# A change to a kernel

A Trainium2 kernel in raw Bass. Each change is traced through the code before it is run; then its result is given, and at the end why.

## The inputs

From the reference program:

~~~python
D_MODEL = 1024
BATCH = 1
SEQ = 512
DEPTH = 1
CHUNK = 64
Q_BLOCK = 128
FOX_HEADS = 8
FOX_HEAD_DIM = 64
FOX_WIDTH = FOX_HEADS * FOX_HEAD_DIM
DIFF_HEADS = 4
DIFF_HALF_DIM = 64
DIFF_HEAD_DIM = 2 * DIFF_HALF_DIM
DIFF_WIDTH = DIFF_HEADS * DIFF_HEAD_DIM
MIX_WIDTH = FOX_WIDTH + DIFF_WIDTH
IN_COLS = 3 * FOX_WIDTH + FOX_HEADS + 3 * DIFF_WIDTH
PEER_HEADS = 8
PEER_N_KEYS = 128
PEER_N_EXPERTS = PEER_N_KEYS * PEER_N_KEYS
PEER_HALF_DIM = 128
PEER_QUERY_DIM = 2 * PEER_HALF_DIM
PEER_TOPK = 16
PEER_TOKEN_BLOCK = 128
RMS_EPS = 1e-6
kernel_name = "hybrid_fox_diffattn_peer_block"
_drawn_inputs = setup_inputs
def setup_inputs(seed: int = 0) -> dict:
    key = jax.random.key(seed)
    ks = jax.random.split(key, 17)
    f32 = jnp.float32
    n = lambda k, shape, sc: jax.random.normal(k, shape, f32) * sc
    return {
        "x": n(ks[0], (BATCH, SEQ, D_MODEL), 1.0),
        "norm1_g": 1.0 + n(ks[1], (DEPTH, D_MODEL), 0.02),
        "w_in": n(ks[2], (DEPTH, D_MODEL, IN_COLS), D_MODEL ** -0.5),
        "b_f": 2.5 + n(ks[3], (DEPTH, FOX_HEADS), 0.5),
        "lambda_q1": n(ks[4], (DEPTH, DIFF_HALF_DIM), 0.1),
        "lambda_k1": n(ks[5], (DEPTH, DIFF_HALF_DIM), 0.1),
        "lambda_q2": n(ks[6], (DEPTH, DIFF_HALF_DIM), 0.1),
        "lambda_k2": n(ks[7], (DEPTH, DIFF_HALF_DIM), 0.1),
        "subln_g": 1.0 + n(ks[8], (DEPTH, DIFF_HEAD_DIM), 0.02),
        "w_out": n(ks[9], (DEPTH, MIX_WIDTH, D_MODEL), MIX_WIDTH ** -0.5),
        "norm2_g": 1.0 + n(ks[10], (DEPTH, D_MODEL), 0.02),
        "peer_w_q": n(ks[11], (DEPTH, D_MODEL, PEER_HEADS * PEER_QUERY_DIM), D_MODEL ** -0.5),
        "peer_sub_keys": n(ks[12], (DEPTH, PEER_HEADS, 2, PEER_N_KEYS, PEER_HALF_DIM), PEER_HALF_DIM ** -0.5),
        "peer_u": n(ks[13], (DEPTH, PEER_N_EXPERTS, D_MODEL), D_MODEL ** -0.5),
        "peer_v": n(ks[14], (DEPTH, PEER_N_EXPERTS, D_MODEL), 0.5),
        "final_g": 1.0 + n(ks[15], (D_MODEL,), 0.02),
    }
def setup_inputs(seed=0):
    import zlib
    import numpy as np
    out = dict(_drawn_inputs(seed))
    spreads = {}
    factors = {}
    for name, (base, spread) in spreads.items():
        noise = np.random.default_rng([zlib.crc32(name.encode()), seed]).standard_normal(out[name].shape)
        drawn = base * np.exp(spread * noise) if base else spread * noise
        out[name] = __import__('jax').numpy.asarray(drawn.astype(out[name].dtype))
    for name, factor in factors.items():
        out[name] = (out[name] * factor).astype(out[name].dtype)
    return out
~~~

## The kernel

This version passes the check below. Parts that the changes do not touch are left out, as marked.

~~~python
import math
from contextlib import ExitStack
import concourse.bass as bass
from concourse import mybir
F32 = mybir.dt.float32
I32 = mybir.dt.int32
U32 = mybir.dt.uint32
ALU = mybir.AluOpType
ACT = mybir.ActivationFunctionType
AX = mybir.AxisListType.X
P = 128
HALF_BANK = 256
BANK = 512
EPS = 1e-6
BIG = 1e30
HUGE = 3e38
LAMBDA_INIT = 0.8 - 0.6 * math.exp(-0.3 * 0)
GROUPS = [[0], [1, 2, 3]]
HOSTS = 1
SHARE_ATTEND = [1.5, 2.2, 3.3, 4.4]
SHARE_ROWS = (3.6, 3.6)
SHARE_COLS = (1.0, 2.2)
EARLY_HEADS = 1
TURN_LAG, VALUES_LAG = 3, 4
COLS = 4
U_RING = 4
V_RING = 4
W_RING = 2
EARLY_PLACES = 6
EARLY_SLABS = 16
S_RING = 6
ROW_RING = 12
FOX = 512
def weight_slabs(w_in, w_out, peer_w_q, heads):
    def rows(a):
        return a.reshape(-1, P, a.shape[1]).transpose(1, 0, 2).reshape(P, -1)
    starts = [base + c for base in (0, FOX, 2 * FOX, 3 * FOX + heads, 4 * FOX + heads, 5 * FOX + heads)
              for c in range(0, FOX, HALF_BANK)]
    d = w_out.shape[0]
    return ([rows(w_in[:, c:c + HALF_BANK]) for c in starts]
            + [rows(w_out[r:r + BANK, c:c + BANK]) for r in range(0, d, BANK) for c in range(0, d, BANK)]
            + [rows(peer_w_q[:, c:c + HALF_BANK]) for c in range(0, peer_w_q.shape[1], HALF_BANK)]
            + [rows(w_in[:, 3 * FOX:3 * FOX + heads])])
def build(nc, x, x_cols, g1_cols, slabs, f_cols, b_f, lambda_q1, lambda_k1, lambda_q2, lambda_k2, subln_g,
          norm2_g, sub_cols, peer_u, peer_v, peer_uv, final_g, out):
    _, SEQ, D = x.shape
    KC = D // P
    FH = b_f.shape[1]
    HD = lambda_q1.shape[1]
    DH = subln_g.shape[1]
    NDH = D // 2 // DH
    FW = FH * HD
    TILES = SEQ // P
    K1 = P
    PH = sub_cols.shape[1] // (2 * P)
    TOPK = 16
    SLAB = HALF_BANK
    CHUNK = 64
    slopes = [2.0 ** (-8.0 * (i + 1) / NDH) for i in range(NDH)]
    HEADS = TILES * PH
# ... lines 61 to 66 left out
    N_IN, N_OUT = len(in_kinds), (D // BANK) ** 2
    ITEMS = FH + NDH
    MAPS = FH + 2 * NDH
    def maps_of(item):
        return [item] if item < FH else [FH + 2 * (item - FH), FH + 2 * (item - FH) + 1]
    def item_of(m):
        return m if m < FH else FH + (m - FH) // 2
    def items_of(half):
        return range(FH) if half == 0 else range(FH, ITEMS)
    def run_of(g, half):
        return [(t, it) for t in GROUPS[g] for it in items_of(half)]
    def steps_of(g, half):
        return len(run_of(g, half)) + VALUES_LAG
    def at_step(g, half, step):
        run = run_of(g, half)
        return run[step] if 0 <= step < len(run) else None
# ... lines 83 to 85 left out
    item_no = {ti: i for i, ti in enumerate(item_list)}
    map_list = [(t, m) for t, it in item_list for m in maps_of(it)]
    map_no = {tm: i for i, tm in enumerate(map_list)}
    def parts_of(g, s):
        return list(range(len(GROUPS[g]))) if in_rows(g, s) else [0, 1]
    def turned(g, s):
        return len(GROUPS[g]) == 1 and in_kinds[s][0] not in ("va", "vb")
    def in_rows(g, s):
        return in_kinds[s][0] in ("va", "vb") or turned(g, s)
    def projections(g, lo, hi):
        ps = []
        for s in range(lo, hi):
            ps += [("project", g, s, q) for q in parts_of(g, s)]
            if s > 0 and turned(g, s - 1) and s > lo:
                ps += [("turn", g, s - 1)]
        assert not turned(g, hi - 1)
        return ps
# ... lines 103 to 117 left out
    def woven(a, b):
        def placed(ps):
            total, at, out = sum(share(p) for p in ps), 0.0, []
            for p in ps:
                at += share(p)
                out.append((at / total, p))
            return out
        return [p for _, p in sorted(placed(a) + placed(b), key=lambda x: x[0])]
    def normed(g, t):
        return [("norm1", g, t), ("xT", g, t)]
# ... lines 128 to 136 left out
        def over(t, half):
            return len(items_of(half)) * (tiles.index(t) + 1) - 1 + VALUES_LAG
# ... lines 139 to 170 left out
    GRP = TOPK // COLS
    SLOTS = HOSTS * PH * GRP
    GAPS = 2 * COLS + 1
# ... lines 174 to 176 left out
    AFTER = [[] for _ in range(SLOTS * GAPS)]
# ... lines 178 to 184 left out
    ORDER = BEFORE + [p for ps in AFTER for p in ps]
    MM = []
# ... lines 187 to 223 left out
    def mm_done(name):
        return mm_no[name] + 1
    ON_SCALAR = ("project", "turn", "mixT", "hT", "query", "keys")
    with ExitStack() as ctx:
        def sb(name, shape, dt=F32):
            return ctx.enter_context(nc.sbuf_tensor(name, shape, dt))
        def sem(name):
            return ctx.enter_context(nc.semaphore(name))
# ... lines 232 to 246 left out
        xs = sb("xs", [P, D])
        hn = sb("hn", [P, D])
        fin = sb("fin", [P, D])
# ... lines 250 to 253 left out
        pT = map_mem[:, S_RING * SEQ:4 * D].rearrange("p (s n) -> p s n", s=2)
# ... lines 255 to 257 left out
        gfb = sb("gfb", [P, D])
# ... lines 259 to 261 left out
        ident = sb("ident", [P, P])
        diag = sb("diag", [P, COLS, P])
# ... lines 264 to 271 left out
        eps = sb("eps", [P, 1])
# ... lines 273 to 276 left out
        stat = sb("stat", [P, 16])
# ... lines 278 to 300 left out
        fin_inv = sb("fin_inv", [P, 1])
        gsum = sb("gsum", [P, 1])
        gate = sb("gate", [P, 2, TOPK])
        hid = sb("hid", [P, 2, TOPK])
        gel = sb("gel", [P, 2, TOPK])
        coef = sb("coef", [P, 2, TOPK])
# ... lines 307 to 317 left out
        EARLY_ROWS, FREED_ROWS = 4, 8
        assert len(row_mem) == ROW_RING
        def bank(name):
            return ctx.enter_context(nc.psum_tensor(name, [P, BANK], F32))
        acc = [bank("acc0"), bank("acc1")]
        mm = [bank("mm0"), bank("mm1"), acc[0]]
        sc_b = [bank("sc0"), bank("sc1"), acc[1]]
        tr_b = bank("tr")
# ... lines 326 to 350 left out
        tr_full, tr_drained = sem("tr_full"), sem("tr_drained")
        pv_done = sem("pv_done")
# ... lines 353 to 357 left out
        row_in = [sem(f"row_in{i}") for i in range(ROW_RING)]
        dot_done = sem("dot_done")
        gelu_done = sem("gelu_done")
        coef_done = sem("coef_done")
        diag_done = sem("diag_done")
        v_used = sem("v_used")
        acc_drained = sem("acc_drained")
        fin_step = sem("fin_step")
        fin_root = sem("fin_root")
        hn_ready = sem("hn_ready")
        out_done = sem("out_done")
        def emptied(name):
            scalar = name[0] in ON_SCALAR
            count = sum((u[0] in ON_SCALAR) == scalar for u in MM[:mm_no[name] + 1])
            return (mm_copied if scalar else mm_drained), count
        def slab_place(n):
            if n < EARLY_SLABS:
                return n % EARLY_PLACES, n - EARLY_PLACES
            early = [m for m in range(EARLY_SLABS) if m % EARLY_PLACES == n % W_RING]
            return n % W_RING, n - W_RING if n >= EARLY_SLABS + W_RING else early[-1]
        def slab_count(n):
            return 1 + (slab_count(slab_place(n)[1]) if slab_place(n)[1] >= 0 else 0)
        def slab_view(n, sl):
            w = slab_mem[slab_place(n)[0]]
            if N_IN <= sl < N_IN + N_OUT:
                return w.rearrange("p (c n) -> p c n", n=BANK)
            return w.rearrange("p (c n) -> p c n", c=KC)
        HOSTED = HOSTS * PH * TOPK
        def row_place(n, c):
            i = TOPK * n + c - HOSTED
            return i % ROW_RING, i // ROW_RING + 1
        def u_row(n, c):
            return row_mem[row_place(n, c)[0]][:, 0:D]
        def v_row(n, c):
            return row_mem[row_place(n, c)[0]][:, D:2 * D]
        def pieces_in(n, grp, gap):
            return AFTER[(n * GRP + grp) * GAPS + gap]
        TK = 28
        TK_IDX = 25
        TK_NEG = 26
        PARTS = 9
        FIN = 3
# ... lines 400 to 402 left out
        def _(sp):
            sp.dma_start(g1c[:, :], g1_cols).then_inc(g1_in, 16)
            sp.dma_start(xs[:, :], x_cols).then_inc(xt_in, 16)
            def load_slab(n):
                g, sl = slab_order[n]
                place, before = slab_place(n)
                if before >= 0:
                    sp.wait_ge(mm_full, slab_last_use[slab_order[before]] + 1)
                sp.dma_start(slab_mem[place], slabs[sl]).then_inc(slab_in[place], 16)
            load_slab(0)
            sp.dma_start(h[:, 0, :], x[0, 0:P, :]).then_inc(x_in[0], 16)
            for n in range(1, EARLY_PLACES - 1):
                load_slab(n)
            sp.dma_start(wf[:, :, :].rearrange("p c n -> p (c n)"), f_cols).then_inc(consts_in, 16)
            sp.dma_start(bf[:, :], b_f.rearrange("a p -> p a")).then_inc(consts_in, 16)
            for i, v in enumerate((lambda_q1, lambda_q2, lambda_k1, lambda_k2)):
                sp.dma_start(lam_in[:, i, :], v).then_inc(consts_in, 16)
            sp.dma_start(sub_c[:, :], subln_g.rearrange("a p -> p a")).then_inc(consts_in, 16)
            for n in range(EARLY_PLACES - 1, N_IN):
                load_slab(n)
            sp.dma_start(g2b[:, :], norm2_g.broadcast_to([P, D])).then_inc(gains_in, 16)
            sp.dma_start(subkT[:, :, :].rearrange("p c n -> p (c n)"), sub_cols).then_inc(subk_in, 16)
            for n in range(N_IN, N_IN + N_OUT + 2):
                load_slab(n)
            for t in range(1, TILES):
                sp.dma_start(h[:, t, :], x[0, t * P:(t + 1) * P, :]).then_inc(x_in[t], 16)
            sp.dma_start(gfb[:, :], final_g.rearrange("(a n) -> a n", a=1).broadcast_to([P, D])).then_inc(out_done, 16)
            for n in range(N_IN + N_OUT + 2, len(slab_order)):
                load_slab(n)
            with sp.Fori(0, TILES) as t:
                sp.wait_ge(fin_step, FIN * t + FIN)
                sp.dma_start(out[0, bass.ds(t * P, P), :], fin[:, :]).then_inc(out_done, 16)
            sp.wait_ge(out_done, 16 * (TILES + 1))
        @block.gpsimd
        def _(pool):
            nc.gpsimd.memset(ident[:, :], 0.0).then_inc(pool_const, 1)
            nc.gpsimd.memset(causal[:, :], 0.0).then_inc(pool_const, 1)
            nc.gpsimd.iota(fin[:, 0:SEQ].bitcast(I32), pattern=[[1, SEQ]], base=-(SEQ - P), channel_multiplier=-1).then_inc(pool_const, 1)
            nc.gpsimd.iota(iota_i[:, :], pattern=[[1, TOPK]], base=0, channel_multiplier=0).then_inc(pool_const, 1)
            pool.wait_ge(pool_const, 4)
            nc.gpsimd.affine_select(out=ident[:, :], in_=ident[:, :], compare_op=ALU.not_equal, fill=1.0,
                                    base=0, pattern=[[-1, P]], channel_multiplier=1).then_inc(pool_const, 1)
            nc.gpsimd.affine_select(out=causal[:, SEQ - P:SEQ], in_=causal[:, SEQ - P:SEQ], compare_op=ALU.is_ge, fill=-BIG,
                                    base=0, pattern=[[-1, P]], channel_multiplier=1).then_inc(pool_const, 1)
            def gather_u(n, c):
                if n or c >= U_RING:
                    pool.wait_ge(dot_done, TOPK * n + c + 1 - U_RING)
                nc.gpsimd.indirect_dma_start(
                    out=u_ring[:, c % U_RING, :], out_offset=None, in_=peer_u[0],
                    in_offset=bass.IndirectOffsetOnAxis(ap=eidx[n % 3][:, c:c + 1], axis=0)).then_inc(u_in[c % U_RING], 16)
            def gather_v(n, c):
                if n or c >= V_RING:
                    pool.wait_ge(v_used, TOPK * n + c + 1 - V_RING)
                nc.gpsimd.indirect_dma_start(
                    out=v_ring[:, c % V_RING, :], out_offset=None, in_=peer_v[0],
                    in_offset=bass.IndirectOffsetOnAxis(ap=eidx[n % 3][:, c:c + 1], axis=0)).then_inc(v_in[c % V_RING], 16)
            def gather_row(n, c):
                place, lap = row_place(n, c)
                if lap > 1:
                    pool.wait_ge(v_used, TOPK * n + c + 1 - ROW_RING)
                elif place == EARLY_ROWS:
                    pool.wait_ge(dot_done, HOSTED)
                    pool.wait_ge(v_used, HOSTED)
                elif place == FREED_ROWS:
                    pool.wait_ge(mm_full, len(MM))
                nc.gpsimd.indirect_dma_start(
                    out=row_mem[place], out_offset=None, in_=peer_uv,
                    in_offset=bass.IndirectOffsetOnAxis(ap=eidx[n % 3][:, c:c + 1], axis=0)).then_inc(row_in[place], 16)
            def numbers_of(n):
                pool.wait_ge(topk_step, TK * n + TK_IDX)
            numbers_of(0)
            for c in range(COLS):
                gather_u(0, c)
            for n in range(PH * HOSTS):
                for c in range(TOPK):
                    ahead = TOPK * n + c + COLS
                    if ahead < HOSTED:
                        if ahead % TOPK == 0:
                            numbers_of(n + 1)
                        gather_u(ahead // TOPK, ahead % TOPK)
                    gather_v(n, c)
            for n in range(PH * HOSTS, HEADS):
                numbers_of(n)
                for c in range(TOPK):
                    gather_row(n, c)
        @block.tensor
        def _(pe):
            def mm_bank(name):
                n = mm_no[name]
                if n >= len(mm):
                    pe.wait_ge(*emptied(MM[n - len(mm)]))
                return mm[n % len(mm)]
            def transposes(name, src):
                b = mm_bank(name)
                for j in range(4):
                    last = nc.tensor.transpose(b[:, j * P:(j + 1) * P], src(j), ident[:, :])
                last.then_inc(mm_full, 1)
            def slab(g, sl):
                n = slab_order.index((g, sl))
                pe.wait_ge(slab_in[slab_place(n)[0]], 16 * slab_count(n))
                return slab_view(n, sl)
            def rows_out(name, j, w):
                bk = mm_bank(name)
                for c in range(KC):
                    if name[1:3] == (0, 0) and c % 4 == 0:
                        pe.wait_ge(xt_ready, c // 4 + 1)
                    last = nc.tensor.matmul(bk[:, 0:SLAB], actT[:, c, j * P:(j + 1) * P], w[:, c, :],
                                            start=(c == 0), stop=(c == KC - 1))
                last.then_inc(mm_full, 1)
            def cols_out(name, n, w, q):
                bk = mm_bank(name)
                for c in range(KC):
                    last = nc.tensor.matmul(bk[:, 0:n], w[:, c, q * P:(q + 1) * P], actT[:, c, 0:n],
                                            start=(c == 0), stop=(c == KC - 1))
                last.then_inc(mm_full, 1)
            def turn(name, at):
                bk = mm_bank(name)
                for q in range(2):
                    last = nc.tensor.transpose(bk[:, q * P:(q + 1) * P], staged[:, at, q * P:(q + 1) * P], ident[:, :])
                last.then_inc(mm_full, 1)
# ... lines 523 to 602 left out
            def attend(g, half, step):
                if step == 0:
                    pe.wait_ge(*emptied(("project", g, N_IN // 2 * (half + 1) - 1, len(GROUPS[g]) - 1)))
                if half == 0:
                    scores(g, half, step)
                    turned_map(g, half, step)
                else:
                    turned_map(g, half, step)
                    scores(g, half, step)
                values(g, half, step)
# ... lines 613 to 632 left out
            def turned_map(g, half, step):
                if at_step(g, half, step - TURN_LAG):
                    t, it = at_step(g, half, step - TURN_LAG)
                    k = item_no[(t, it)]
                    if it < FH:
                        pe.wait_ge(exp_done, map_no[(t, it)] + 1)
                    else:
                        pe.wait_ge(comb_done, NDH * t + it - FH + 1)
                    if k >= 1:
                        pe.wait_ge(tr_drained, k)
                    slot = map_no[(t, maps_of(it)[0])] % S_RING
                    for q in range(t + 1):
                        last = nc.tensor.transpose(tr_b[:, q * P:(q + 1) * P], s_maps[:, slot, q * P:(q + 1) * P], ident[:, :])
                    last.then_inc(tr_full, 1)
            def values(g, half, step):
                if at_step(g, half, step - VALUES_LAG):
                    t, it = at_step(g, half, step - VALUES_LAG)
                    k = item_no[(t, it)]
                    pe.wait_ge(tr_drained, k + 1)
                    if it == items_of(half)[0] and half_no[(t, half)] > 0:
                        pe.wait_ge(o_drained, half_no[(t, half)])
                    w = HD if it < FH else DH
                    col = HD * it if it < FH else DH * (it - FH)
                    vcol = col if it < FH else FW + col
                    for q in range(t + 1):
                        last = nc.tensor.matmul(o_b[:, col:col + w], pT[:, k % 2, q * P:(q + 1) * P], v_all[:, q, vcol:vcol + w],
                                                start=(q == 0), stop=(q == t))
                    last.then_inc(pv_done, 1)
            def peer_group(n, g0):
                for c in range(g0, g0 + COLS):
                    if n % PH == 0 and c == 0:
                        pe.wait_ge(acc_drained, 2 * (n // PH))
                    place, lap = row_place(n, c)
                    pe.wait_ge(row_in[place], 16 * lap)
                    pe.wait_ge(diag_done, TOPK * n + c + 1 - HOSTED)
                    for half in range(2):
                        last = nc.tensor.matmul(acc[half][:, :], diag[:, c % COLS, :], v_row(n, c)[:, half * BANK:(half + 1) * BANK],
                                                start=(n % PH == 0 and c == 0), stop=(n % PH == PH - 1 and c == TOPK - 1))
                    last.then_inc(v_used, 1)
            pe.wait_ge(pool_const, 6)
            for p_ in BEFORE:
                piece(*p_)
            for tile in range(HOSTS):
                for n in range(PH * tile, PH * tile + PH):
                    for grp in range(GRP):
                        for gap in range(GAPS):
                            for p_ in pieces_in(n, grp, gap):
# ... lines 680 to 684 left out
        def _(act):
            asked = [0]
            given = [0]
            def mm_wait(name):
                act.wait_ge(mm_full, mm_done(name))
                return mm[mm_no[name] % len(mm)]
            def four(b):
                return b[:, :].rearrange("p (c n) -> p c n", c=4)
            def root(dst, src, scale, count=None):
                asked[0] += 1
                given[0] += 1
                act.wait_ge(norm_ask, asked[0])
                nc.scalar.activation(dst, src, ACT.Sqrt, scale=scale, bias=eps[:, 0:1]).then_inc(act_norm, 1)
            def norm_rows(kind, t, st):
                if xs_prev.get((kind, t)) is not None:
                    act.wait_ge(mm_full, mm_done(xs_prev[(kind, t)]))
                if xs_no.get((kind, t), 0) > 1:
                    act.wait_ge(xs_ready, xs_no[(kind, t)] - 1)
                nc.scalar.activation(xs[:, :] if t or kind != "norm1" else hn[:, :], h[:, t, :], ACT.Square,
                                     accum_out=stat[:, st:st + 1]).then_inc(squared, 1)
                act.wait_ge(squared, squares[(kind, t)])
                nc.scalar.activation(stat[:, st + 1:st + 2], stat[:, st:st + 1], ACT.Sqrt, scale=1.0 / D,
                                     bias=eps[:, 0:1]).then_inc(act_norm, 1)
                given[0] += 1
            def query_scale(knd, ch):
                return HD ** -0.5 if knd == "qa" else -(HD ** -0.5) / slopes[ch - KC // 2]
            def piece(kind, *p):
# ... lines 712 to 765 left out
                elif kind == "query":
# ... lines 767 to 769 left out
                    if len(GROUPS[g]) > 1:
                        nc.scalar.activation(qyT[:, c2 % 3, 0:n], bk[:, 0:n], ACT.Copy).then_inc(mm_copied, 1)
                    elif c2 % 2 == 0:
                        nc.scalar.activation(staged[:, c2 // 2 % 2, :], bk[:, 0:SLAB], ACT.Copy).then_inc(mm_copied, 1)
                    else:
                        for q in range(2):
                            last = nc.scalar.activation(qyT[:, (c2 - 1 + q) % 3, 0:n], bk[:, q * P:(q + 1) * P], ACT.Copy)
                        last.then_inc(mm_copied, 1)
                elif kind == "keys":
                    g, hd = p
                    for t in GROUPS[g]:
                        bk = mm_wait(("keys", hd, t))
                        nc.scalar.activation(key_sc[:, PH * t + hd, :], bk[:, 0:2 * K1], ACT.Copy).then_inc(mm_copied, 1)
                elif kind == "lambda":
                    asked[0] += 1
                    given[0] += 1
                    act.wait_ge(norm_ask, asked[0])
                    nc.scalar.activation(lam_s[0:1, 2:4], lam_s[0:1, 0:2], ACT.Exp).then_inc(act_norm, 1)
                elif kind == "forget":
                    n = P * len(GROUPS[p[0]])
                    asked[0] += 1
                    act.wait_ge(norm_ask, asked[0])
                    nc.scalar.activation(e_f[:, 0:n], e_f[:, 0:n], ACT.Exp, scale=-1.0).then_inc(act_norm, 1)
                    given[0] += 2
                    act.wait_ge(act_norm, given[0] - 1)
                    nc.scalar.activation(e_f[:, 0:n], e_f[:, 0:n], ACT.Ln, bias=1.0).then_inc(act_norm, 1)
                elif kind == "attend":
                    g, half, step = p
                    if at_step(g, half, step - TURN_LAG):
                        t, it = at_step(g, half, step - TURN_LAG)
                        k, nk = item_no[(t, it)], P * (t + 1)
                        act.wait_ge(tr_full, k + 1)
                        if k >= 2:
                            act.wait_ge(pv_done, k - 1)
                        nc.scalar.activation(pT[:, k % 2, 0:nk], tr_b[:, 0:nk], ACT.Copy).then_inc(tr_drained, 1)
                    if at_step(g, half, step):
                        t, it = at_step(g, half, step)
                        for m in maps_of(it):
                            k = map_no[(t, m)]
                            act.wait_ge(sc_drained, k + 1)
                            s = s_maps[:, k % S_RING, 0:P * (t + 1)]
                            nc.scalar.activation(s, s, ACT.Exp, scale=-1.0, bias=negmax[t % 2][:, m:m + 1],
                                                 accum_out=rowsum[t % 2][:, m:m + 1]).then_inc(exp_done, 1)
            def gate_exp(n):
                act.wait_ge(topk_step, TK * n + TK_NEG)
                nc.scalar.activation(gexp[:, :], top_v[:, :], ACT.Exp, bias=gneg[:, 0:1], accum_out=gsum[:, 0:1]).then_inc(gexp_done, 1)
            def gelu(n, par, g0):
                act.wait_ge(dot_done, TOPK * n + g0 + COLS)
                nc.scalar.activation(gel[:, par, g0:g0 + COLS], hid[:, par, g0:g0 + COLS], ACT.Gelu).then_inc(gelu_done, 1)
            def peer_group(n, par, g0):
                gelu(n, par, g0)
                act.wait_ge(coef_done, GRP * n + g0 // COLS + 1)
                for c in range(COLS):
                    act.wait_ge(v_used, TOPK * n + g0 + c + 1 - COLS)
                    nc.scalar.activation(diag[:, c, :], ident[:, :], ACT.Copy,
                                         scale=coef[:, par, g0 + c:g0 + c + 1]).then_inc(diag_done, 1)
            def fin_rt(t):
                act.wait_ge(fin_step, FIN * t + 1)
                nc.scalar.activation(stat[:, 7:8], stat[:, 6:7], ACT.Sqrt, scale=1.0 / D, bias=eps[:, 0:1]).then_inc(fin_root, 1)
            act.wait_ge(eps_ready, 1)
            nc.scalar.activation(fin_inv[:, :], eps[:, :], ACT.Sqrt)
            act.wait_ge(pool_const, 6)
            for p_ in BEFORE:
                piece(*p_)
            gate_exp(0)
            for tile in range(HOSTS):
# ... lines 836 to 839 left out
                                gelu(n, n % 2, grp * COLS)
                            for p_ in pieces_in(n, grp, gap):
                                piece(*p_)
                        if tile and n == PH * tile and grp == 0:
                            fin_rt(tile - 1)
                        if grp == 2:
                            gate_exp(n + 1)
            for n in range(PH * HOSTS, HEADS):
                for grp in range(GRP):
                    peer_group(n, n % 2, grp * COLS)
                    if n % PH == 0 and grp == 0:
                        fin_rt(n // PH - 1)
                    if grp == 2 and n + 1 < HEADS:
                        gate_exp(n + 1)
            fin_rt(TILES - 1)
        @block.vector
        def _(dve):
            chain = [0]
            rooted = [0]
            handed = [0]
            def link(ins):
                chain[0] += 1
                ins.then_inc(dve_chain, 1)
                dve.wait_ge(dve_chain, chain[0])
            def from_act(ins, steps=1):
                ins.then_inc(norm_ask, 1)
                rooted[0] += steps
                dve.wait_ge(act_norm, rooted[0])
            def mm_wait(name):
                dve.wait_ge(mm_full, mm_done(name))
                return mm[mm_no[name] % len(mm)]
            def four(b):
                return b[:, :].rearrange("p (c n) -> p c n", c=4)
            def half_of(odd):
                return ident[0:FH, 0:FH].rearrange("p (a b) -> p a b", b=2)[:, :, odd]
            def norm_root():
                rooted[0] += 1
                dve.wait_ge(act_norm, rooted[0])
# ... lines 878 to 1012 left out
            def after_topk(n, k):
                dve.wait_ge(topk_step, TK * n + k)
            def topk_first(n, par):
                dve.wait_ge(*emptied(("keys", n % PH, n // PH)))
                def after(k):
                    after_topk(n, k)
                s1 = [key_sc[:, n, 0:K1], key_sc[:, n, K1:2 * K1]]
                for q in range(2):
                    nc.vector.max(tk_v[:, q, 0:8], s1[q]).then_inc(topk_step, 1)
                for q in range(2):
                    after(q + 1)
                    nc.vector.match_replace(tk_w[:, q, :], tk_v[:, q, 0:8], s1[q], -HUGE).then_inc(topk_step, 1)
                for q in range(2):
                    nc.vector.max_index(tk_i[:, q, 0:8], tk_v[:, q, 0:8], s1[q]).then_inc(topk_step, 1)
                for q in range(2):
                    after(q + 3)
                    nc.vector.max(tk_v[:, q, 8:16], tk_w[:, q, :]).then_inc(topk_step, 1)
                for q in range(2):
                    after(q + 7)
                    nc.vector.max_index(tk_i[:, q, 8:16], tk_v[:, q, 8:16], tk_w[:, q, :]).then_inc(topk_step, 1)
                nc.vector.tensor_tensor(out=cand[:, :, :], in0=tk_v[:, 0, :].unsqueeze(2).broadcast_to([P, TOPK, TOPK]),
                                        in1=tk_v[:, 1, :].unsqueeze(1).broadcast_to([P, TOPK, TOPK]),
                                        op=ALU.add).then_inc(topk_step, 1)
                after(10)
                nc.vector.tensor_copy(tk_if[:, :, :], tk_i[:, :, :]).then_inc(topk_step, 1)
            def topk_second(n, par, part):
                def after(k):
                    after_topk(n, k)
# ... lines 1041 to 1073 left out
                else:
                    after(23)
                    nc.vector.tensor_reduce(picked[:, :, :].rearrange("p a b -> p (a b)"), onehot[:, :, :], AX, ALU.add).then_inc(topk_step, 1)
                    after(24)
                    if n >= 3:
                        dve.wait_ge(v_used, TOPK * (n - 2))
                    nc.vector.scalar_tensor_tensor(out=eidx[n % 3][:, :], in0=picked[:, 0, :], scalar=float(K1), in1=picked[:, 1, :],
                                                   op0=ALU.mult, op1=ALU.add).then_inc(topk_step, 1)
                    nc.vector.tensor_scalar(gneg[:, :], top_v[:, 0:1], -1.0, None, ALU.mult).then_inc(topk_step, 1)
            def topk_gates(n, par):
                def after(k):
                    after_topk(n, k)
                dve.wait_ge(gexp_done, n + 1)
                nc.vector.reciprocal(gsum[:, :], gsum[:, :]).then_inc(topk_step, 1)
                after(27)
                nc.vector.tensor_scalar(gate[:, par, :], gexp[:, :], gsum[:, 0:1], None, ALU.mult).then_inc(topk_step, 1)
                after(28)
            def dot(n, par, c):
                dve.wait_ge(u_in[c % U_RING], 16 * (TOPK // U_RING) * n + 16 * (c // U_RING + 1))
                nc.vector.tensor_tensor_reduce(out=u_ring[:, c % U_RING, :], in0=u_ring[:, c % U_RING, :], in1=hn[:, :],
                                               scale=1.0, scalar=0.0, op0=ALU.mult, op1=ALU.add,
                                               accum_out=hid[:, par, c:c + 1]).then_inc(dot_done, 1)
            def row_dots(n, par, g0):
                for c in range(g0, g0 + COLS):
                    place, lap = row_place(n, c)
                    dve.wait_ge(row_in[place], 16 * lap)
                    nc.vector.tensor_tensor_reduce(out=u_row(n, c), in0=u_row(n, c), in1=hn[:, :],
                                                   scale=1.0, scalar=0.0, op0=ALU.mult, op1=ALU.add,
                                                   accum_out=hid[:, par, c:c + 1]).then_inc(dot_done, 1)
            def coefs(n, par, g0):
                dve.wait_ge(gelu_done, GRP * n + g0 // COLS + 1)
                nc.vector.tensor_tensor(out=coef[:, par, g0:g0 + COLS], in0=gel[:, par, g0:g0 + COLS],
                                        in1=gate[:, par, g0:g0 + COLS], op=ALU.mult).then_inc(coef_done, 1)
            def add_row(n, par, c):
                dve.wait_ge(v_in[c % V_RING], 16 * (TOPK // V_RING) * n + 16 * (c // V_RING + 1))
                dve.wait_ge(coef_done, GRP * n + c // COLS + 1)
                if n or c:
                    dve.wait_ge(v_used, TOPK * n + c)
                ht = h[:, n // PH, :]
                nc.vector.scalar_tensor_tensor(out=ht, in0=v_ring[:, c % V_RING, :], scalar=coef[:, par, c:c + 1], in1=ht,
                                               op0=ALU.mult, op1=ALU.add).then_inc(v_used, 1)
            def hn_tile(t):
                ht = h[:, t, :] if isinstance(t, int) else h[:, bass.ds(t, 1), :].rearrange("p a n -> p (a n)")
                rt = rstd2[:, t:t + 1] if isinstance(t, int) else rstd2[:, bass.ds(t, 1)]
                nc.vector.scalar_tensor_tensor(out=hn[:, :], in0=ht, scalar=rt, in1=g2b[:, :], op0=ALU.mult, op1=ALU.mult).then_inc(hn_ready, 1)
                dve.wait_ge(hn_ready, t + 1)
            def fin_tile(t):
                dve.wait_ge(v_used, PH * TOPK * (t + 1))
                dve.nop(nofuse=True)
                dve.wait_ge(out_done, 16 * (t + 1))
                dve.nop(nofuse=True)
                for half in range(2):
                    cols = slice(half * BANK, (half + 1) * BANK)
                    ht = h[:, t, cols] if isinstance(t, int) else h[:, bass.ds(t, 1), cols].rearrange("p a n -> p (a n)")
                    nc.vector.tensor_tensor(out=fin[:, cols], in0=acc[half][:, :], in1=ht, op=ALU.add).then_inc(acc_drained, 1)
                dve.wait_ge(acc_drained, 2 * t + 2)
                nc.vector.tensor_tensor_reduce(out=xs[:, :], in0=fin[:, :], in1=fin[:, :], scale=1.0, scalar=0.0,
                                               op0=ALU.mult, op1=ALU.add, accum_out=stat[:, 6:7]).then_inc(fin_step, 1)
                dve.wait_ge(fin_root, t + 1)
                nc.vector.reciprocal(fin_inv[:, :], stat[:, 7:8]).then_inc(fin_step, 1)
                dve.wait_ge(fin_step, FIN * t + 2)
                nc.vector.scalar_tensor_tensor(out=fin[:, :], in0=fin[:, :], scalar=fin_inv[:, 0:1], in1=gfb[:, :],
                                               op0=ALU.mult, op1=ALU.mult).then_inc(fin_step, 1)
            nc.vector.memset(ones[:, :], 1.0)
            nc.vector.memset(ones_row[:, :], 1.0)
            nc.vector.memset(eps[:, :], EPS).then_inc(eps_ready, 1)
            nc.vector.memset(selq[:, :, :, :], 0.0)
            link(nc.vector.memset(caug[:, :], 0.0))
# ... lines 1142 to 1159 left out
            def topk_all(n, par):
                topk_first(n, par)
                for part in range(PARTS):
                    topk_second(n, par, part)
                topk_gates(n, par)
            def next_head(n, par, grp):
                if grp == 0:
                    topk_first(n + 1, 1 - par)
                elif grp == 1:
                    for part in range(PARTS):
                        topk_second(n + 1, 1 - par, part)
                elif grp == 3:
                    topk_gates(n + 1, 1 - par)
# ... lines 1173 to 1201 left out
                dve.wait_ge(*emptied(MM[-1]))
                dve.wait_ge(*emptied(next(u for u in reversed(MM) if u[0] not in ON_SCALAR)))
                for half in range(2):
                    link(nc.vector.memset(acc[half][:, :], 0.0))
            for n in range(PH * HOSTS, HEADS):
                t, par = n // PH, n % 2
                if n % PH == 0:
                    hn_tile(t)
                for grp in range(GRP):
                    row_dots(n, par, grp * COLS)
                    coefs(n, par, grp * COLS)
                    if n % PH == 0 and grp == 0:
                        fin_tile(t - 1)
                    if grp == 0 and n + 1 < HEADS:
                        if n == PH * HOSTS:
                            topk_first(n + 1, 1 - par)
                        for part in range(PARTS):
                            topk_second(n + 1, 1 - par, part)
                    elif grp == 3:
                        if n + 1 < HEADS:
                            topk_gates(n + 1, 1 - par)
                        if n + 2 < HEADS:
                            topk_first(n + 2, par)
            fin_tile(TILES - 1)
_TABLES = ('peer_u', 'peer_v')
_INS = ['x', 'x_cols', 'g1_cols', 'slabs', 'f_cols', 'b_f', 'lambda_q1', 'lambda_k1', 'lambda_q2', 'lambda_k2', 'subln_g',
        'norm2_g', 'sub_cols', 'peer_u', 'peer_v', 'peer_uv', 'final_g']
def kernel(**inputs):
    import numpy as _np
    import concourse.bacc as _bacc
    from concourse import mybir as _mybir
    from concourse.bass_utils import run_bass_kernel_spmd as _run
    nc = _bacc.Bacc("TRN2", target_bir_lowering=False, num_devices=1)
# ... lines 1235 to 1243 left out
    for name in _INS:
        a = _np.ascontiguousarray(given[name])
        arrays[f"in_{name}_dram"] = a
        args.append(nc.dram_tensor(f"in_{name}_dram", a.shape, _mybir.dt.from_np(a.dtype), kind="ExternalInput").ap())
    shape = inputs['x'].shape
    args.append(nc.dram_tensor("out_0_dram", shape, _mybir.dt.from_np(_np.dtype('float32')), kind="ExternalOutput").ap())
# ... lines 1250 to 1253 left out
~~~

## The check

Each version is built for the chip and then run in the instruction-level simulator with its race detector on. The run must end, and the outputs must be finite and agree with the reference within bounds. A version can fail by a data race, a semaphore race, a deadlock, NaN or inf, wrong values, a read of memory that it has not written, or a refusal by the build. The simulator fills memory that was never written with NaN and refuses most reads of bytes that still belong to an earlier tile.

## Change 1, to the kernel above

~~~diff
--- before.py
+++ after.py
@@ -364,6 +364,9 @@
         acc_drained = sem("acc_drained")
         fin_step = sem("fin_step")
         fin_root = sem("fin_root")
+        last_made = sem("last_made")
+        last_squared = sem("last_squared")
+        last_scaled = sem("last_scaled")
         hn_ready = sem("hn_ready")
         out_done = sem("out_done")
         def emptied(name):
@@ -429,10 +432,14 @@
             sp.dma_start(gfb[:, :], final_g.rearrange("(a n) -> a n", a=1).broadcast_to([P, D])).then_inc(out_done, 16)
             for n in range(N_IN + N_OUT + 2, len(slab_order)):
                 load_slab(n)
-            with sp.Fori(0, TILES) as t:
+            for t in range(TILES - 1):
                 sp.wait_ge(fin_step, FIN * t + FIN)
-                sp.dma_start(out[0, bass.ds(t * P, P), :], fin[:, :]).then_inc(out_done, 16)
-            sp.wait_ge(out_done, 16 * (TILES + 1))
+                sp.dma_start(out[0, t * P:(t + 1) * P, :], fin[:, :]).then_inc(out_done, 16)
+            sp.wait_ge(fin_step, FIN * TILES)
+            sp.dma_start(out[0, SEQ - P:SEQ, BANK:D], fin[:, BANK:D]).then_inc(out_done, 16)
+            sp.wait_ge(last_scaled, 1)
+            sp.dma_start(out[0, SEQ - P:SEQ, 0:BANK], fin[:, 0:BANK]).then_inc(out_done, 16)
+            sp.wait_ge(out_done, 16 * (TILES + 2))
         @block.gpsimd
         def _(pool):
             nc.gpsimd.memset(ident[:, :], 0.0).then_inc(pool_const, 1)
@@ -660,14 +667,20 @@
                     last.then_inc(pv_done, 1)
             def peer_group(n, g0):
                 for c in range(g0, g0 + COLS):
-                    if n % PH == 0 and c == 0:
+                    first = n % PH == 0 and c == 0
+                    if first:
                         pe.wait_ge(acc_drained, 2 * (n // PH))
+                    if first and n // PH == TILES - 1:
+                        first = False
+                        for half in range(2):
+                            nc.tensor.matmul(acc[half][:, :], ident[:, :], h[:, TILES - 1, half * BANK:(half + 1) * BANK],
+                                             start=True, stop=False)
                     place, lap = row_place(n, c)
                     pe.wait_ge(row_in[place], 16 * lap)
                     pe.wait_ge(diag_done, TOPK * n + c + 1 - HOSTED)
                     for half in range(2):
                         last = nc.tensor.matmul(acc[half][:, :], diag[:, c % COLS, :], v_row(n, c)[:, half * BANK:(half + 1) * BANK],
-                                                start=(n % PH == 0 and c == 0), stop=(n % PH == PH - 1 and c == TOPK - 1))
+                                                start=first, stop=(n % PH == PH - 1 and c == TOPK - 1))
                     last.then_inc(v_used, 1)
             pe.wait_ge(pool_const, 6)
             for p_ in BEFORE:
@@ -795,13 +808,6 @@
                     nc.scalar.activation(e_f[:, 0:n], e_f[:, 0:n], ACT.Ln, bias=1.0).then_inc(act_norm, 1)
                 elif kind == "attend":
                     g, half, step = p
-                    if at_step(g, half, step - TURN_LAG):
-                        t, it = at_step(g, half, step - TURN_LAG)
-                        k, nk = item_no[(t, it)], P * (t + 1)
-                        act.wait_ge(tr_full, k + 1)
-                        if k >= 2:
-                            act.wait_ge(pv_done, k - 1)
-                        nc.scalar.activation(pT[:, k % 2, 0:nk], tr_b[:, 0:nk], ACT.Copy).then_inc(tr_drained, 1)
                     if at_step(g, half, step):
                         t, it = at_step(g, half, step)
                         for m in maps_of(it):
@@ -810,6 +816,13 @@
                             s = s_maps[:, k % S_RING, 0:P * (t + 1)]
                             nc.scalar.activation(s, s, ACT.Exp, scale=-1.0, bias=negmax[t % 2][:, m:m + 1],
                                                  accum_out=rowsum[t % 2][:, m:m + 1]).then_inc(exp_done, 1)
+                    if at_step(g, half, step - TURN_LAG):
+                        t, it = at_step(g, half, step - TURN_LAG)
+                        k, nk = item_no[(t, it)], P * (t + 1)
+                        act.wait_ge(tr_full, k + 1)
+                        if k >= 2:
+                            act.wait_ge(pv_done, k - 1)
+                        nc.scalar.activation(pT[:, k % 2, 0:nk], tr_b[:, 0:nk], ACT.Copy).then_inc(tr_drained, 1)
             def gate_exp(n):
                 act.wait_ge(topk_step, TK * n + TK_NEG)
                 nc.scalar.activation(gexp[:, :], top_v[:, :], ACT.Exp, bias=gneg[:, 0:1], accum_out=gsum[:, 0:1]).then_inc(gexp_done, 1)
@@ -823,6 +836,25 @@
                     act.wait_ge(v_used, TOPK * n + g0 + c + 1 - COLS)
                     nc.scalar.activation(diag[:, c, :], ident[:, :], ACT.Copy,
                                          scale=coef[:, par, g0 + c:g0 + c + 1]).then_inc(diag_done, 1)
+            def peer_last(n, par, g0):
+                for c in range(g0, g0 + COLS):
+                    act.wait_ge(dot_done, TOPK * n + c + 1)
+                    nc.scalar.activation(gel[:, par, c:c + 1], hid[:, par, c:c + 1], ACT.Gelu).then_inc(gelu_done, 1)
+                    act.wait_ge(coef_done, GRP * n + c - g0 + GRP)
+                    act.wait_ge(v_used, TOPK * n + c + 1 - COLS)
+                    nc.scalar.activation(diag[:, c - g0, :], ident[:, :], ACT.Copy,
+                                         scale=coef[:, par, c:c + 1]).then_inc(diag_done, 1)
+            def fin_last(t):
+                act.wait_ge(v_used, PH * TOPK * TILES)
+                for half in range(2):
+                    if half:
+                        act.wait_ge(last_made, 1)
+                    nc.scalar.activation(xs[:, half * BANK:(half + 1) * BANK], acc[half][:, :], ACT.Square,
+                                         accum_out=stat[:, 8 + half:9 + half]).then_inc(last_squared, 1)
+                act.wait_ge(fin_step, FIN * t + 1)
+                nc.scalar.activation(stat[:, 7:8], stat[:, 10:11], ACT.Sqrt, scale=1.0 / D, bias=eps[:, 0:1]).then_inc(fin_root, 1)
+                act.wait_ge(fin_step, FIN * t + 2)
+                nc.scalar.activation(fin[:, 0:BANK], fin[:, 0:BANK], ACT.Copy, scale=fin_inv[:, 0:1]).then_inc(last_scaled, 1)
             def fin_rt(t):
                 act.wait_ge(fin_step, FIN * t + 1)
                 nc.scalar.activation(stat[:, 7:8], stat[:, 6:7], ACT.Sqrt, scale=1.0 / D, bias=eps[:, 0:1]).then_inc(fin_root, 1)
@@ -846,12 +878,15 @@
                             gate_exp(n + 1)
             for n in range(PH * HOSTS, HEADS):
                 for grp in range(GRP):
+                    if n == HEADS - 1 and grp == GRP - 1:
+                        peer_last(n, n % 2, grp * COLS)
+                        break
                     peer_group(n, n % 2, grp * COLS)
                     if n % PH == 0 and grp == 0:
                         fin_rt(n // PH - 1)
                     if grp == 2 and n + 1 < HEADS:
                         gate_exp(n + 1)
-            fin_rt(TILES - 1)
+            fin_last(TILES - 1)
         @block.vector
         def _(dve):
             chain = [0]
@@ -1100,6 +1135,16 @@
                     nc.vector.tensor_tensor_reduce(out=u_row(n, c), in0=u_row(n, c), in1=hn[:, :],
                                                    scale=1.0, scalar=0.0, op0=ALU.mult, op1=ALU.add,
                                                    accum_out=hid[:, par, c:c + 1]).then_inc(dot_done, 1)
+            def last_rows(n, par, g0):
+                for c in range(g0, g0 + COLS):
+                    place, lap = row_place(n, c)
+                    dve.wait_ge(row_in[place], 16 * lap)
+                    nc.vector.tensor_tensor_reduce(out=u_row(n, c), in0=u_row(n, c), in1=hn[:, :],
+                                                   scale=1.0, scalar=0.0, op0=ALU.mult, op1=ALU.add,
+                                                   accum_out=hid[:, par, c:c + 1]).then_inc(dot_done, 1)
+                    dve.wait_ge(gelu_done, GRP * n + c - g0 + GRP)
+                    nc.vector.tensor_tensor(out=coef[:, par, c:c + 1], in0=gel[:, par, c:c + 1],
+                                            in1=gate[:, par, c:c + 1], op=ALU.mult).then_inc(coef_done, 1)
             def coefs(n, par, g0):
                 dve.wait_ge(gelu_done, GRP * n + g0 // COLS + 1)
                 nc.vector.tensor_tensor(out=coef[:, par, g0:g0 + COLS], in0=gel[:, par, g0:g0 + COLS],
@@ -1117,6 +1162,23 @@
                 rt = rstd2[:, t:t + 1] if isinstance(t, int) else rstd2[:, bass.ds(t, 1)]
                 nc.vector.scalar_tensor_tensor(out=hn[:, :], in0=ht, scalar=rt, in1=g2b[:, :], op0=ALU.mult, op1=ALU.mult).then_inc(hn_ready, 1)
                 dve.wait_ge(hn_ready, t + 1)
+            def fin_last(t):
+                dve.wait_ge(v_used, PH * TOPK * TILES)
+                dve.nop(nofuse=True)
+                dve.wait_ge(out_done, 16 * TILES)
+                dve.nop(nofuse=True)
+                for half in (1, 0):
+                    cols = slice(half * BANK, (half + 1) * BANK)
+                    if half == 0:
+                        dve.wait_ge(last_squared, 1)
+                    nc.vector.tensor_tensor(out=fin[:, cols], in0=acc[half][:, :], in1=gfb[:, cols], op=ALU.mult).then_inc(last_made, 1)
+                dve.wait_ge(last_squared, 2)
+                nc.vector.tensor_tensor(out=stat[:, 10:11], in0=stat[:, 8:9], in1=stat[:, 9:10], op=ALU.add).then_inc(fin_step, 1)
+                dve.wait_ge(fin_root, t + 1)
+                nc.vector.reciprocal(fin_inv[:, :], stat[:, 7:8]).then_inc(fin_step, 1)
+                dve.wait_ge(fin_step, FIN * t + 2)
+                dve.wait_ge(last_made, 2)
+                nc.vector.tensor_scalar(fin[:, BANK:D], fin[:, BANK:D], fin_inv[:, 0:1], None, ALU.mult).then_inc(fin_step, 1)
             def fin_tile(t):
                 dve.wait_ge(v_used, PH * TOPK * (t + 1))
                 dve.nop(nofuse=True)
@@ -1208,6 +1270,9 @@
                 if n % PH == 0:
                     hn_tile(t)
                 for grp in range(GRP):
+                    if n == HEADS - 1 and grp == GRP - 1:
+                        last_rows(n, par, grp * COLS)
+                        break
                     row_dots(n, par, grp * COLS)
                     coefs(n, par, grp * COLS)
                     if n % PH == 0 and grp == 0:
@@ -1222,7 +1287,7 @@
                             topk_gates(n + 1, 1 - par)
                         if n + 2 < HEADS:
                             topk_first(n + 2, par)
-            fin_tile(TILES - 1)
+            fin_last(TILES - 1)
 _TABLES = ('peer_u', 'peer_v')
 _INS = ['x', 'x_cols', 'g1_cols', 'slabs', 'f_cols', 'b_f', 'lambda_q1', 'lambda_k1', 'lambda_q2', 'lambda_k2', 'subln_g',
         'norm2_g', 'sub_cols', 'peer_u', 'peer_v', 'peer_uv', 'final_g']
~~~

### Trace

1. The hunks in order.
- Three new semaphores: `last_made`, `last_squared`, `last_scaled`.
- Sync: the store loop is unrolled for tiles 0 to 2; tile 3 is stored in two halves; the final wait becomes `16 * (TILES + 2)`.
- PE `peer_group`: tile 3 seeds `acc[0]`, `acc[1]` with an identity matmul of `h[:, 3, :]`.
- Scalar `attend`: the `pT` copy moves behind the Exp.
- Scalar `peer_last`, `fin_last`: `gel`, `diag`, `xs`, `acc`, `stat[:, 8:11]`, `stat[:, 7:8]`, `fin[:, 0:BANK]`.
- The scalar main loop calls them.
- Vector `last_rows`, `fin_last`: `hid`, `coef`, `fin`, `acc`, `gfb`, `fin_inv`.
- The vector main loop calls them.

2. Numbers. TILES = 4, PH = 8, HEADS = 32, GRP = 4, HOSTED = 128, FIN = 3. The last group is n = 31, g0 = 12, par = 1.

3. `out_done`. Increments: the `gfb` load, three tile stores, two half stores, 6 × 16 = 96, equal to `16 * (TILES + 2)`. Vector `fin_last` waits for 64. Can a half store fill that count early? The first waits for `fin_step >= 12`, which `fin_last` itself raises after its wait for 64. So 64 means `gfb` and tiles 0 to 2. The two halves fly together on one semaphore, but only the total 96 is waited on, and their regions of `out` are disjoint.

4. Last group counts. Before it, `gelu_done` and `coef_done` stand at 4 × 31 + 3 = 127. For c = 12: scalar waits `dot_done >= 509`, which is the dot of c = 12 (496 + 12 + 1); Gelu makes `gelu_done` 128; vector waits 124 + 0 + 4 = 128; `coef_done` becomes 128 and scalar waits for 128. For c = 15: 512, 131, 131. `act.wait_ge(v_used, TOPK * n + c + 1 - COLS)` is 505 for c = 12, the matmul of c = 8, which read `diag[:, 0, :]`. PE waits `diag_done >= 509 - 128 = 381`; scalar has given 16 × 23 + 12 = 380 before, so 381 is this copy. Is there a cycle? Dot 13 needs `row_in` for index 381, whose gather waits `v_used >= 498`, matmul c = 1, long reachable. The chain runs forward only.

5. The seed. At n = 24, c = 0 PE waits `acc_drained >= 6`, given by `fin_tile(2)`, so both banks have been read out. The seed uses `start=True`; `first` is then False, so the row matmuls add onto bits that the seed set over all 128 partitions and 512 columns. The Trainium skill, "PSUM — Partial Sum Buffer", names an identity matmul with the first flag as the way to seed a nonzero value. Operands: fp32 SBUF both, output one fp32 bank. Is `h[:, 3, :]` final? Its vector writers lie in lines left out; the printed vector code ahead of the main loop waits for the `emptied` counts of the last uses, and `acc_drained` comes from later vector instructions. For tile 3 no printed line writes `h` in the main loop.

6. PSUM access in the ending. Both engines first wait `v_used >= 512`, carried by the last matmul, to `acc[1]`; matmuls complete in program order, so the one to `acc[0]` is done too. Scalar reads `acc[0]` while vector reads `acc[1]`. Scalar's read of `acc[1]` waits `last_made >= 1`; vector's read of `acc[0]` waits `last_squared >= 1`. Each engine enters the other bank only after the first reader completed. Vector on `acc[0]` may overlap scalar on `acc[1]`: different banks. Each `tensor_tensor` has one PSUM input.

7. `xs` as scalar output. The previous writer is `fin_tile(2)`'s reduce, which raised `fin_step` to 7; scalar waited for 7 in `fin_rt(2)`. The two Square outputs are disjoint halves, with separate accumulator columns 8 and 9 inside `stat[P, 16]`. Whether left-out lines use columns 8 to 10 is not visible; any such use ends before the main loop.

8. Statistic chain, t = 3. `fin_step` is 9 on entry. The add waits `last_squared >= 2` and makes 10. Scalar waits 10, writes `stat[:, 7:8]`, `fin_root` becomes 4; the earlier reader of that column raised `fin_step` to 8, below 10. Vector waits 4, writes `fin_inv`, makes 11; it waits 11 and `last_made >= 2`, scales `fin[:, 512:1024]`, makes 12. Is `fin_inv` overwritten under its earlier reader, the step that made 9? Store 2 waited for 9 and vector waited for store 2 through `out_done >= 64`. The same wait frees `fin` for rewriting.

9. Scalar's scaling of `fin[:, 0:BANK]`. It waits only `fin_step >= 11`, while vector's write of that half increments `last_made`, on which scalar waited only for 1. Is the write ordered? Vector's half-0 write precedes in its queue the add (10) and the reciprocal (11). Queue order alone, without an awaited increment on a later instruction, would not show completion. The write needs `last_squared >= 1`, the add needs 2; the reciprocal is two instructions later and sits behind `dve.wait_ge(fin_root, 4)`, a round trip through scalar. The Trainium skill, "VectorE: DVE Perf Modes", states that the next operation does not start until the pipe empties, warns that this is no visibility fence for the adjacent operation, and reports that one intervening operation removes the staleness. The add intervenes, and the increment fires on the reciprocal's completion. The access closes on that increment, since scalar waits for it and the reciprocal follows the write in vector's queue. The store of this half waits `last_scaled >= 1`.

10. Values. `acc` holds h plus the expert sum; the result is `acc * gfb * fin_inv` with the squares taken from `acc`, the same as `fin_tile`.

11. The `attend` reorder. The waits move with the copy block. At step s scalar now does Exp(s), needing `sc_drained`, then the copy of item s − 3. Half 0: PE runs scores(s), turn(s − 3), values(s − 4); these need Exp(s − 3) and copy(s − 4), both from earlier scalar steps. Half 1: turn(s − 3) precedes scores(s) and waits `tr_drained >= k`, the copy from step s − 1. Does scores(s) need copy(s − 3)? The `s_maps` slot reuse: two maps an item, `S_RING` = 6, so item s reuses the slot of item s − 3, which PE's transposes read, just ahead in half 1. The guard for that slot is in the vector `attend`, left out. Were it `tr_drained`, a cycle would form; the order in half 1, turn before scores, fits `tr_full` as the guard, but the line is not printed.

12. Weighing. No printed line yields a fault. Riskiest new access: scalar's in-place scaling of `fin[:, 0:BANK]`, closed by `act.wait_ge(fin_step, FIN * t + 2)` two vector instructions after the write; a race report there is the likeliest failure. Second is a deadlock from the reorder through unprinted waits. The forecast is a pass.

Verdict before the run: it passes the check (chance of passing: 66 in 100).

### Result

The version passed the check. It also gave the right result on a Trainium2 chip.

## Why change 1 passed

A near version failed with a data race:

~~~text
PsumBankConflict: PSUM bank conflict (core 0): DVE READ(acc1) and the earlier Activation READ(acc1) both use PSUM bank 1, partitions 0-31, and nothing orders them: the earlier instruction is Activation instruction #834 and engine DVE is only synchronized with Activation instructions through #832.
Prior Instruction I-7839 : ACT Activation out=[dt.float32@xs_set+512:[[1024, 128], [1, 512]], dt.float32@stat_set+9:[[16, 128], [1, 1]]] in=[dt.float32@acc1_set:[[512, 128], [1, 512]], 0, 1, 0] func=ActivationFunctionType.Square  update:S[last_squared]++1
[cut]
~~~

From that version to this one:

~~~diff
--- before.py
+++ after.py
@@ -848,4 +848,6 @@
                 act.wait_ge(v_used, PH * TOPK * TILES)
                 for half in range(2):
+                    if half:
+                        act.wait_ge(last_made, 1)
                     nc.scalar.activation(xs[:, half * BANK:(half + 1) * BANK], acc[half][:, :], ACT.Square,
                                          accum_out=stat[:, 8 + half:9 + half]).then_inc(last_squared, 1)
@@ -1168,4 +1170,6 @@
                 for half in (1, 0):
                     cols = slice(half * BANK, (half + 1) * BANK)
+                    if half == 0:
+                        dve.wait_ge(last_squared, 1)
                     nc.vector.tensor_tensor(out=fin[:, cols], in0=acc[half][:, :], in1=gfb[:, cols], op=ALU.mult).then_inc(last_made, 1)
                 dve.wait_ge(last_squared, 2)
~~~

The riskiest place is the new ending, where the scalar `fin_last` and the vector `fin_last` both read `acc[0]` and `acc[1]` once `v_used` reaches 512. The deciding rule is in the Trainium skill, "PSUM — Partial Sum Buffer": two engines on one bank and quadrant at once collide, reads against reads included. The message applies the same rule.

Scalar takes the banks in the order 0, 1 and vector in the order 1, 0. Two waits keep them apart. `act.wait_ge(last_made, 1)` holds the Square of `acc[1]` until the vector multiply out of `acc[1]` has completed. `dve.wait_ge(last_squared, 1)` holds the vector multiply out of `acc[0]` until the Square of `acc[0]` has completed.

The near version lacked both waits, so after `v_used` nothing ordered the two engines' reads. The message names that pair on `acc1`: the DVE read, and I-7839, the Square writing `xs_set+512` and `stat_set+9`, which is scalar half 1. The first hunk closes it. The second hunk guards the mirror case on `acc[0]`, which no message shows; a version with only the first wait was not run. By the skill page, such a collision on a chip gives status 1004 and wrong reads; the near version on a chip was not run.

The trace in hindsight. The forecast was right. Step 6 decided it, naming both bank waits and the crossed order. Step 12 ranked the scaling of `fin[:, 0:BANK]` as riskiest, while the near version's fault lay in the bank reads of step 6. The result settles two doubts for this check: the race detector accepted step 9's access behind `act.wait_ge(fin_step, FIN * t + 2)`, and the `attend` reorder of step 11 did not hang, in the simulator or in the chip run. Steps 5, 7 and 11 rested on left-out lines; step 11's `tr_full` as the slot guard was a guess and stays unshown.

To carry over. When a change makes the scalar and vector engines both read the same PSUM banks after the last matmul, check bank by bank that the second reader is ordered after the first, as here by a wait on a semaphore raised by the first reader's instruction. A shared wait on the matmul does not separate two reads.
